# A transformer layer with gated sequence mixing and a 32-expert MoE

A Trainium2 kernel in Tile, and a series of changes to it. Each change is traced through the code, then its result is given.

The kernel normalises 256 tokens, mixes them along the sequence, routes them to 32 experts and normalises the sum into the output. Experts are handled in 16 pairs: `gather` collects up to 64 tokens per expert by matmul, `hidden` and `outputs` multiply by weights streamed into a ring of `slot` tiles, and `scatter` adds the gated rows into `acc`. PSUM is split by tag into four `"h"`, two `"m"` and two `"y"` banks. Data dependencies and slot releases are tracked automatically, and `in_order` and `tc.issue_after` add edges that fix the order on one engine. Experts with more than 64 tokens are served by a conditional loop at the end.

## The inputs

The reference program's inputs, by name, type and shape:

~~~text
x: float32 [1, 256, 1024]
positions: int32 [1, 256]
ln_in_g: float32 [1024]
ln_in_b: float32 [1024]
w_in: float32 [1, 1024, 3088]
gla_gate_w: float32 [1, 16, 256]
gla_gate_b: float32 [1, 256]
gla_norm_g: float32 [1, 128]
ret_norm_g: float32 [1, 512]
ret_norm_b: float32 [1, 512]
w_out: float32 [1, 1024, 1024]
ln1_g: float32 [1, 1024]
ln1_b: float32 [1, 1024]
router_w: float32 [1, 1024, 32]
router_b: float32 [1, 32]
moe_w1: float32 [1, 32, 1024, 2048]
moe_b1: float32 [1, 32, 2048]
moe_w2: float32 [1, 32, 1024, 1024]
moe_b2: float32 [1, 32, 1024]
ln2_g: float32 [1, 1024]
ln2_b: float32 [1, 1024]
~~~

## The kernel

This version passes the check below. Parts that the changes do not touch are left out, as marked.

~~~python
import math
from contextlib import ExitStack
import numpy as np
import concourse.bass as bass
import concourse.tile as tile
from concourse import mybir
from concourse.bass import ds
from concourse.masks import make_identity
from concourse._compat import with_exitstack
F32 = mybir.dt.float32
F32R = mybir.dt.float32r
I32 = mybir.dt.int32
U8 = mybir.dt.uint8
AF = mybir.ActivationFunctionType
ALU = mybir.AluOpType
AX = mybir.AxisListType
P = 128
D = 1024
S = 256
KC = D // P
NT = S // P
CH = 64
NCH = S // CH
E = 32
CAP = 64
EPS = 1e-5
ALPHA = 2.0 ** 0.25
BIG = 3.0e38
SIGM = "sigmoid_and_others"
WARM = (10, 8, 6)
WARM2 = 10
NS = 20
WH, WL = 3, 2
TRIG = "trig_and_small"
EXPLN = "natural_log_exp_and_others"
GIN, BIN, G1, B1, G2, B2, RG, RB, GG, IVF, SGN, NROW = 0, 8, 16, 24, 32, 40, 48, 52, 56, 57, 58, 59
@with_exitstack
def tile_layer(ctx: ExitStack, tc: tile.TileContext, x, positions, rows_d, bc_d, gate_d, w_in, wglr_d,
               w_out, rw_d, router_b, bias_d, moe_w1, moe_w2, out):
    nc = tc.nc
    V, A, G, T = nc.vector, nc.scalar, nc.gpsimd, nc.tensor
    def pool(stack, name, bufs=1, **kw):
        return stack.enter_context(tc.tile_pool(name=name, bufs=bufs, **kw))
    const = pool(ctx, "const")
    slots_pool = pool(ctx, "slots")
    psum = pool(ctx, "psum", bufs=2, space=bass.MemoryType.PSUM)
    late = ctx.enter_context(ExitStack())
    hl = pool(late, "hl", side="right")
    def bank(tag, name):
        return psum.tile([P, 512], F32, tag=tag, name=name, bufs=4 if tag == "h" else 2)
    def slot(i, name, dt=F32):
        if i == NS:
            return const.tile([P, 2048], dt, tag="tokA", name=name)
        return slots_pool.tile([P, 2048], dt, tag=f"s{i}", name=name)
    def cut(tl, sizes, kinds):
        res_, at = [], 0
        for n, kd in zip(sizes, kinds):
            v = tl[:, at:at + n]
            at += n
            res_.append(v if kd is None else v.rearrange(kd[0], **kd[1]))
        assert at <= 2048
        return res_
    CT = ("p (c t) -> p c t", dict(c=2))
    def granule(i, src, k, n, name):
        g = slot(i, name).rearrange("p (k n) -> p k n", k=k)
        nc.sync.dma_start(g, src.rearrange("(k p) n -> p k n", p=P))
        return g
    def preload(table, after):
        with tc.issue_after(after.ins):
            A.preload_act_table_set(table)
    xt = const.tile([P, NT, D], F32, name="xt", tag="tokA")
    for t in range(NT):
        (nc.scalar if t else nc.sync).dma_start(xt[:, t, :], x[0, t * P:(t + 1) * P, :])
    gb0 = slot(10, "ln_in").rearrange("p (a n) -> p a n", a=2)
    nc.scalar.dma_start(gb0[0:1], bc_d.rearrange("(o a) n -> o a n", o=1))
    s19 = slot(19, "misc")
    rotq, rotk, gatew, glrT, scan, upf, rows, w_glr = cut(
        s19, (512, 512, 256, 256, 128, 128, 128, 128),
        (CT, CT, None, None, None, None, None, ("p (k n) -> p k n", dict(k=KC))))
    gatew, glrT = gatew[0:48], glrT[0:48]
    s18 = slot(18, "rscore")
# ... lines 82 to 84 left out
    def w_cols(c0, name, sl):
        return [granule(sl[kh], wi[kh * 512:(kh + 1) * 512, c0:c0 + 512], 4, 512, f"{name}{kh}") for kh in range(2)]
    w_gqk = w_cols(0, "w_gqk", (0, 1))
    nc.sync.dma_start(rows[:NROW], rows_d)
    nc.sync.dma_start(posi, positions.to_broadcast([P, S]))
    nc.sync.dma_start(w_glr, wglr_d.rearrange("p (k n) -> p k n", k=KC))
    nc.sync.dma_start(gatew[0:32], gate_d)
    nc.sync.dma_start(gatew[32:48], gate_d[0:16])
    A.preload_act_table_set(EXPLN)
    ident = const.tile([P, P], F32, name="ident")
    make_identity(nc, ident)
    G.memset(scan, 1.0 / 16.0)
    G.affine_select(out=scan, in_=scan, compare_op=ALU.is_ge, fill=0.0, base=0,
# ... lines 98 to 103 left out
    up = const.tile([P, P], U8, name="up")
    G.tensor_copy(up, upf)
    ones = const.tile([P, P], F32, name="ones")
    G.memset(ones, 1.0)
    G.memset(glrT[0:32], 1.0)
    s17 = slot(17, "gscore")
    sg, ang, turns = cut(s17, (1536, 256, 256), (("p (b h i) -> p b h i", dict(b=3, h=4)), None, None))
    G.memset(sg[CH:P, 0:2, :, 0:CH], 0.0)
    seats = const.tile([P, CAP], F32, name="seats")
    G.iota(seats, pattern=[[1, CAP]], base=1, channel_multiplier=0, allow_small_or_imprecise_dtypes=True)
    sel = const.tile([P, E], F32, name="sel")
    G.memset(sel, 0.0)
    for i in range(4):
        G.affine_select(out=sel, in_=sel, compare_op=ALU.not_equal, fill=1.0, base=-32 * i,
                        pattern=[[-1, E]], channel_multiplier=1)
    lx = const.tile([P, NT, E + 4], F32, name="lx")
    G.memset(lx[:, :, E:], BIG)
    warm = bank("y", "warm")
    def keep_warm(n, after=None):
        with tc.issue_after(after.ins) if after else ExitStack():
            for _ in range(n):
                T.transpose(warm[:, 0:P], ident, ident)
    keep_warm(WARM[0])
    spreads = {}
    for q in range(2):
        for a in range(2):
            spreads[a, q] = bank("h", f"gb0{a}{q}")
            spread_ = T.matmul(spreads[a, q], ones[0:1, :], gb0[0:1, a, q * 512:(q + 1) * 512], start=True, stop=True)
    keep_warm(WARM[1], spread_)
    def small(name, n, tag, dt=F32):
        return const.tile([P, n], dt, name=name, tag=f"{tag}{n}", bufs=2)
    def newton(y, w, ve, vh=None):
        if vh is not None:
            V.scalar_tensor_tensor(w, y, vh, y, op0=ALU.mult, op1=ALU.mult)
        else:
            V.tensor_mul(w, y, y)
            V.scalar_tensor_tensor(w, w, -0.5, ve, op0=ALU.mult, op1=ALU.mult)
        return V.scalar_tensor_tensor(y, w, 1.5, y, op0=ALU.add, op1=ALU.mult)
    rstd_exp = []
    def rstd_act(var, name, after=None):
        vh, y, w = (small(name + q, 1, q) for q in ("_v", "_y", "_w"))
        V.tensor_scalar(vh, var, -0.5, -0.5 * EPS, op0=ALU.mult, op1=ALU.add)
        A.activation(y, vh, AF.Ln, scale=-2.0)
        rstd_exp.append(A.activation(y, y, AF.Exp, scale=-0.5))
        with tc.issue_after(after().ins) if after else ExitStack():
            newton(y, w, None, vh)
        return y
    def rstd_dve(var, n, name):
        ve, y, w = (small(name + q, n, q) for q in ("_v", "_y", "_w"))
        V.tensor_scalar(ve, var, EPS, None, op0=ALU.add)
        V.tensor_scalar(y.bitcast(I32), ve.bitcast(I32), -0.5, 1597463007.0, op0=ALU.mult, op1=ALU.add)
        for _ in range(3):
            newton(y, w, ve)
        return y
    def stats_tiles(name):
        return (const.tile([P, 2, 6], F32, name=name + "_st", tag="lnst", bufs=2),
                const.tile([P, 2], F32, name=name + "_mv", tag="lnmv", bufs=2))
    highs, lows = [], []
    def split(src, k, n, name, into=None, eng=V):
        if into is None:
            into = (hl.tile([P, 512], F32R, name=name + "_h", tag="wh", bufs=WH),
                    hl.tile([P, 512], F32R, name=name + "_l", tag="wl", bufs=WL))
        hi, lo = (v[:, 0:k * n].rearrange("p (k n) -> p k n", k=k) for v in into)
        with tc.issue_after(first_h.ins) if len(highs) == 2 else ExitStack():
            highs.append(A.activation(hi, src, AF.Copy))
        lows.append(eng.tensor_sub(lo, src, hi.bitcast(F32)))
        return hi, lo
    hTh, hTl = (slot(i, nm, F32R).rearrange("p (q t k s) -> p q t k s", q=2, t=NT, k=4) for i, nm in ((11, "hTh"), (12, "hTl")))
    res = const.tile([P, NT, D], F32, name="res")
    mvs, rs, lasts = [], [], {}
    def centred(t, q):
        qs = slice(q * 512, (q + 1) * 512)
        with tc.issue_after(lasts["n"].ins) if q else ExitStack():
            return V.scalar_tensor_tensor(res[:, t, qs], xt[:, t, qs], mvs[t][:, 0:1], spreads[0, q], op0=ALU.subtract, op1=ALU.mult)
    for t in range(NT):
        st, mv = stats_tiles(f"ln0_{t}")
        for i in range(2):
            V.bn_stats(st[:, i, :], xt[:, t, i * 512:(i + 1) * 512])
        V.bn_aggr(mv, st)
        mvs.append(mv)
        rs.append(rstd_act(mv[:, 1:2], f"ln0_{t}", lambda: centred(t, 0)))
    preload(TRIG, rstd_exp[-1])
    def stem(q):
        qs = slice(q * 512, (q + 1) * 512)
        for t in range(NT):
            with tc.issue_after(lasts["l"].ins) if q else ExitStack():
                lasts["n"] = V.scalar_tensor_tensor(res[:, t, qs], res[:, t, qs], rs[t], spreads[1, q], op0=ALU.mult, op1=ALU.add)
        for t in range(NT):
            pt = bank("m", f"phT{t}{q}").rearrange("p (k t) -> p k t", k=4)
            for k in range(4):
                c = 4 * q + k
                with tc.issue_after(lasts["p"].ins) if q else ExitStack():
                    lasts["t"] = T.transpose(pt[:, k, :], res[:, t, c * P:(c + 1) * P], ident)
            lasts["h"] = A.activation(hTh[:, q, t], pt, AF.Copy)
            lasts["l"] = V.tensor_sub(hTl[:, q, t], pt, hTh[:, q, t].bitcast(F32))
    stem(0)
    for t in range(NT):
        centred(t, 1)
    first_h = lasts["h"]
    keep_warm(WARM[2], lasts["t"])
    cols = const.tile([P, NROW], F32, name="cols")
    def columns():
        pc = bank("m", "pc")
        with tc.issue_after(lasts["p"].ins):
            T.transpose(pc[:, :NROW], rows[:NROW], ident[:NROW, :NROW])
        A.activation(cols, pc[:, :NROW], AF.Copy)
    def chunk(v, k, t=None):
        return v[:, k // 4, :, k % 4, :] if t is None else v[:, k // 4, t, k % 4, :]
    def proj_T(w, name, early=False):
        ps = [bank("h", f"p_{name}{j}").rearrange("p (c t) -> p c t", c=2) for j in range(2)]
        for kh in range(2):
            for j in range(2):
                for c in range(2):
                    c0 = j * 256 + c * P
                    hi, lo = split(w[kh][:, :, c0:c0 + P], 4, P, f"{name}{j}{kh}{c}", eng=G if early and not (kh or j) else V)
                    for i, (a, b) in enumerate(((hi, hTh), (lo, hTh), (hi, hTl))):
                        for k in range(4):
                            mm = T.matmul(ps[j][:, c, :].rearrange("p (t s) -> p t s", t=NT), a[:, k, :], chunk(b, 4 * kh + k),
                                     start=(kh == 0 and c == 0 and k == 0 and i == 0),
                                     stop=(kh == 1 and c == 1 and k == 3 and i == 2), skip_group_check=True)
                if early and not kh:
# ... lines 225 to 233 left out
    logs = hl.tile([P, 2048], F32, name="logs", tag="oTh")
# ... lines 235 to 249 left out
    MAGIC = 12582912.0
# ... lines 251 to 266 left out
    ghl = hl.tile([P, 512], F32R, name="glr_hl", tag="wh", bufs=WH)[:, 0:KC * 48].rearrange("p (k n) -> p k n", k=KC)
# ... lines 268 to 286 left out
    ends, eb, enb, edb = cut(hl.tile([P, 2048], F32, name="decays", tag="oTl"), (2 * NCH, 512, 512, 512),
# ... lines 288 to 309 left out
    def rotate(raw, rot):
        V.tensor_mul(rot, raw, cos[:, None, :].to_broadcast([P, 2, S]))
# ... lines 312 to 321 left out
    def decays():
        V.tensor_copy(ends, b4[:, :, CH - 1:CH])
        V.tensor_sub(edb.rearrange("p c (n s) -> p (c n) s", s=CH), ends.to_broadcast([P, 2 * NCH, CH]), b4)
        A.activation(enb, pb, AF.Exp, scale=-1.0)
        A.activation(eb, pb, AF.Exp)
        last_exp[0] = A.activation(edb, edb, AF.Exp)
    def own_keys():
        V.tensor_mul(kn, gkT, enb)
        A.activation(ka4[:, 1::2, :], kn4[:, 1::2, :], AF.Copy)
    def own_queries():
        V.tensor_mul(qe, gqT, eb)
        A.activation(qx[:, :, 0:CH], qe[:, :, P:P + CH], AF.Copy)
    def end_keys():
        V.tensor_mul(kd, gkT, edb)
        A.activation(ka4[:, 0::2, :], kd4[:, 0::2, :], AF.Copy)
        A.activation(kx[:, :, CH:P], kd[:, :, CH:P], AF.Copy)
    def cross():
        for c in range(2):
            V.tensor_scalar(kx[:, c, 0:CH], kd[:, c, 0:CH], eb[:, c, 2 * CH - 1:2 * CH], None, op0=ALU.mult)
            V.tensor_scalar(qx[:, c, CH:P], qe[:, c, P + CH:S], eb[:, c, 3 * CH - 1:3 * CH], None, op0=ALU.mult)
# ... lines 342 to 392 left out
    o = const.tile([P, NT, 8, P], F32, name="o", tag="tokA")
# ... lines 394 to 432 left out
    rbt = const.tile([P, E], F32, name="rbt")
# ... lines 434 to 436 left out
    rws = const.tile([P, 2, E], F32, name="rws")
    V.tensor_reduce(rws[:, 0, :], rwg.rearrange("p k e -> p e k"), axis=AX.X, op=ALU.add)
    V.tensor_reduce(rws[:, 1, :], rwb.rearrange("p k e -> p e k"), axis=AX.X, op=ALU.add)
    ncs = const.tile([P, E], F32, name="ncs")
    c0 = const.tile([P, E], F32, name="c0")
# ... lines 442 to 449 left out
    oTh = hl.tile([P, 2048], F32R, name="oTh").rearrange("p (c t) -> p c t", c=8)
    oTl = hl.tile([P, 2048], F32R, name="oTl").rearrange("p (c t) -> p c t", c=8)
# ... lines 452 to 472 left out
    def mix_unit(kk, n, parts, t):
        ts = slice(t * P, (t + 1) * P)
        for i, (a, b) in enumerate(((oTh, 0), (oTl, 0), (oTh, 1))):
            mm = T.matmul(pm[t][n], a[:, kk, ts], parts[b][:, 0, :], start=(kk == 0 and i == 0), stop=(kk == 7 and i == 2))
        return mm
# ... lines 478 to 489 left out
    mask = const.tile([P, NT, E], F32, name="mask")
    gate = const.tile([P, NT, E], F32, name="gate")
    pos = const.tile([P, NT, E], F32, name="pos")
    top = const.tile([P, NT, 8], F32, name="top")
# ... lines 494 to 496 left out
    chain = [None]
    def in_order(fn):
        with tc.issue_after(chain[0].ins) if chain[0] else ExitStack():
            mm = fn()
        chain[0] = mm or chain[0]
# ... lines 502 to 508 left out
            def turn(at=at, pt=banks[at // m]):
                for k in range(at, at + m, P):
                    last = T.transpose(pt[:, k:k + P], res[:, t, n * 512 + k:n * 512 + k + P], ident)
                done.append(A.activation(s1T[:, at:at + m], pt[:, at:at + m], AF.Copy))
                return last
            def logits(at=at):
                for k in range(at // P, (at + m) // P):
                    last = T.matmul(pls[:, t, :], s1T[:, k * P:(k + 1) * P], rwg[:, 4 * n + k, :],
                                    start=(t == 0 and n == 0 and k == 0), stop=(n == 1 and k == 3), skip_group_check=True)
                return last
# ... lines 519 to 537 left out
    def rank(t):
        for j in range(t + 1):
            mm = T.matmul(pk[:, t, :], upto if j == t else ones, mask[:, j, :], start=False, stop=(j == t), skip_group_check=True)
        V.tensor_mul(pos[:, t, :], pk[:, t, :], mask[:, t, :])
        return mm
    def unit(kk, n, t):
        in_order(lambda: mix_unit(kk, n, held[kk, n], t))
# ... lines 545 to 567 left out
    late.close()
    mp = pool(ctx, "mp", side="right", reuse_waits="tile")
    bt = mp.tile([P, 3, 512], F32R, name="bt")
    def load_biases():
        for a in range(3):
            bs = mp.tile([P, 512], F32, name=f"bs{a}", tag="glu", bufs=2)
# ... lines 574 to 583 left out
    def finish_routing():
# ... lines 585 to 587 left out
        most = const.tile([1, 1], F32, name="most")
        mosti = const.tile([1, 1], I32, name="mosti")
# ... lines 590 to 601 left out
    def gather(pos2, name, between=None):
        hot = mp.tile([P, NT, P], F32, name="hot" + name, tag="hot")
        xg = mp.tile([P, KC, P], F32, name="xg" + name, tag="xg")
        px = [bank("m", f"px{name}{kk}").rearrange("p (k s) -> p k s", k=4) for kk in range(2)]
        def tile_products(t):
            for c in range(KC):
                in_order(lambda: T.matmul(px[c // 4][:, c % 4, :], res[:, t, c * P:(c + 1) * P], hot[:, t, :],
                                          start=(t == 0 and c % 4 == 0), stop=(t == NT - 1 and c % 4 == 3), skip_group_check=True))
        for t in range(NT):
            if between and t:
                in_order(between)
            V.tensor_tensor(hot[:, t, :].rearrange("p (e s) -> p e s", e=2),
                            seats[:, None, :].to_broadcast([P, 2, CAP]),
                            pos2[:, t, :, None].to_broadcast([P, 2, CAP]), op=ALU.is_equal)
            tile_products(t)
        for c in range(KC):
            gs, bs = cols[:, G1 + c:G1 + c + 1], cols[:, B1 + c:B1 + c + 1]
            if c >= 4:
                lasts["xa"] = A.activation(xg[:, c, :], px[c // 4][:, c % 4, :], AF.Identity, bias=bs, scale=gs)
            else:
                lasts["xv"] = V.tensor_scalar(xg[:, c, :], px[c // 4][:, c % 4, :], gs, bs, op0=ALU.mult, op1=ALU.add)
        return hot, xg
    def pair_product(ps, lhs, k, ws, last=False, first=False):
        for i in range(2):
            in_order(lambda: T.matmul(ps[i * CAP:(i + 1) * CAP, :], lhs[:, k, i * CAP:(i + 1) * CAP], ws[i],
                                      start=first, stop=last, skip_group_check=True))
    def set_bias(ps, bsel, nb, at=0, last=False):
        r0 = 64 * (nb % 2)
        in_order(lambda: T.matmul(ps, bsel[r0:r0 + 64, :], bt[r0:r0 + 64, nb // 2, at:at + ps.shape[-1]], start=not last, stop=last,
                                  skip_group_check=True, tile_position=(r0, 0)))
    def selector(sel2, name):
        bsel = mp.tile([P, P], F32R, name="bsel" + name, tag="bsel")
        G.tensor_copy(bsel.rearrange("p (e s) -> p e s", e=2), sel2[:, :, None].to_broadcast([P, 2, CAP]))
        return bsel
    def hidden(xg, sel2, load, name, early=None, bias_last=False):
        bsel = selector(sel2, name)
        blocks = (0, 2, 1, 3)
        ps = [bank("h", f"ph{name}{b}") for b in blocks]
        if not bias_last:
            for j, b in enumerate(blocks):
                set_bias(ps[j], bsel, b)
        for k in range(KC):
            ws = [load("w1", i, k) for i in range(2)]
            for j, b in enumerate(blocks):
                pair_product(ps[j], xg, k, [w[:, b * 512:(b + 1) * 512] for w in ws], k == KC - 1 and not bias_last, k == 0 and bias_last)
            if k == 1 and early:
                early()
        if bias_last:
            for j, b in enumerate(blocks):
                set_bias(ps[j], bsel, b, last=True)
        turns_, sigs = zip(*(activate(hf, ps[2 * hf:2 * hf + 2], name) for hf in range(2)))
        return turns_, bsel, sigs[-1]
    def turned(turns_, name, tag="y", home=None):
        if home is None:
            aT = mp.tile([P, KC, P], F32, name="aT" + name, tag="aT")
            y = mp.tile([P, D], F32, name="y" + name, tag="y")
        else:
            aT, y = home[:, 0:D].rearrange("p (k s) -> p k s", k=KC), home[:, D:2 * D]
        for turn in turns_:
            turn(aT, tag)
        return aT, y
    last_act = [None]
    def activate(hf, ps, name):
        pglu, plin = ps
        glu = mp.tile([P, 512], F32, name=f"glu{name}{hf}", tag="glu", bufs=2)
        with tc.issue_after(last_act[0].ins) if hf else ExitStack():
            V.tensor_scalar(glu, pglu, 7.0, None, op0=ALU.min)
        sig = A.activation(pglu, glu, AF.Sigmoid, scale=1.702)
        V.tensor_scalar(plin, plin, 7.0, -7.0, op0=ALU.min, op1=ALU.max)
        V.tensor_mul(glu, glu, pglu)
        last_act[0] = V.scalar_tensor_tensor(glu, plin, 1.0, glu, op0=ALU.add, op1=ALU.mult)
        units = glu.rearrange("s (g p k) -> s g k p", g=2, k=2)
        def turn(aT, tag):
            pa = bank(tag, f"pa{name}{hf}").rearrange("p (k s) -> p k s", k=4)
            for k in range(4):
                in_order(lambda: T.transpose(pa[:, k, :], units[:, k // 2, k % 2, :], ident))
            A.activation(aT[:, hf * 4:hf * 4 + 4, :], pa, AF.Copy)
        return turn, sig
    def biased(bsel, name, tag="y"):
        py = [bank(tag, f"py{name}{n}") for n in range(2)]
        for n in range(2):
            set_bias(py[n], bsel, 4 + n)
        return py
    def outputs(aT, y, py, load, name, between=None):
        for g in range(4):
            ws = [load("w2", i, g) for i in range(2)]
            for k in range(2):
                for n in range(2):
                    pair_product(py[n], aT, 2 * g + k, [w.rearrange("p (k n) -> p k n", k=2)[:, k, n * 512:(n + 1) * 512] for w in ws],
                                 g == 3 and k == 1)
            if g == 1 and between:
                between()
        for n in range(2):
            A.activation(y[:, n * 512:(n + 1) * 512], py[n], AF.Copy)
        return y
    def gated(hot, gate2, name):
        hog = mp.tile([P, NT, P], F32, name="hog" + name, tag="hog")
        for t in range(NT):
            h_ = hot[:, t, :].rearrange("p (e s) -> p e s", e=2)
            G.tensor_tensor(hog[:, t, :].rearrange("p (e s) -> p e s", e=2), h_,
                            gate2[:, t, :, None].to_broadcast([P, 2, CAP]), op=ALU.mult)
        pg_ = bank("m", "pg" + name).rearrange("p (t s) -> p t s", t=4)
        for t in range(NT):
            in_order(lambda: T.transpose(pg_[:, t, :], hog[:, t, :], ident))
        gT = mp.tile([P, NT, P], F32, name="gT" + name, tag="gT", bufs=2)
        A.activation(gT, pg_[:, 0:NT, :], AF.Copy)
        return gT
    def row_slot(i, c_, name):
        rs = slot(i, name).rearrange("p (a n) -> p a n", a=2)
        nc.sync.dma_start(rs[0:1], rows_d[c_:c_ + 16, :].rearrange("(o a k) p -> o a (k p)", o=1, a=2))
        return rs
    def spread(row, tag, name):
        ps = bank(tag, name)
        in_order(lambda: T.matmul(ps, ones[0:1, :], row, start=True, stop=True))
        return ps
    st2 = const.tile([P, NT, 2, 6], F32, name="st2")
    mv2 = const.tile([P, NT, 2], F32, name="mv2")
    nmr2 = const.tile([P, 1], F32, name="nmr2")
    def scatter(y, gT, at, n, name, stats=False, tag="m", first=False):
        for t in range(NT):
            po = bank(tag, f"po{name}{at}{t}")
            in_order(lambda: T.matmul(po[:, 0:n], gT[:, t, :], y[:, at:at + n], start=True, stop=True))
            if first:
                V.tensor_copy(acc[:, t, at:at + n], po[:, 0:n])
            else:
                V.tensor_add(acc[:, t, at:at + n], acc[:, t, at:at + n], po[:, 0:n])
            if stats:
                V.bn_stats(st2[:, t, at // 512, :], acc[:, t, at:at + n])
    order = [5, 14, 17, 6, 7, 13, 16, 18, 19, 8, 9, NS, 0, 1, 11, 12, 10, 4, 3, 2, 15]
    ring = [s_ for s_ in order if s_ != NS]
    seq = [0]
    kept = None
    def next_slot():
        while True:
            i = seq[0]
            seq[0] += 1
            s_ = order[i] if i < len(order) else ring[(i - len(order)) % NS]
            if s_ != kept:
                return s_
    NP = E // 2
    hots, xgs = {}, {}
    def begin(p, between=None):
        hots[p], xgs[p] = gather(pos[:, :, 2 * p:2 * p + 2], f"_{p}", between)
    begin(0, lambda: rank(1))
    acc = None
    gb2 = None
    gTs, ys = {}, {}
    routed = []
    def gates(p):
        if p == 0:
            routed.append(finish_routing())
        gTs[p] = gated(hots[p], gate[:, :, 2 * p:2 * p + 2], f"_{p}")
    def finish(p):
        for n in range(2):
            scatter(ys[p], gTs[p], n * 512, 512, f"_{p}", tag="my"[n], first=(p == 0))
    def residual(rs):
        for n in range(2):
            ns = slice(n * 512, (n + 1) * 512)
            pg1, pb1 = (spread(rs[0:1, a, ns], "m", f"h1{n}{a}") for a in range(2))
            for t in range(NT):
                h1 = mp.tile([P, 512], F32, name=f"h1_{n}{t}", tag="glu", bufs=2)
                V.scalar_tensor_tensor(h1, res[:, t, ns], ALPHA, pg1, op0=ALU.mult, op1=ALU.mult)
                V.tensor_add(acc[:, t, ns], acc[:, t, ns], h1)
                V.scalar_tensor_tensor(acc[:, t, ns], pb1, ALPHA, acc[:, t, ns], op0=ALU.mult, op1=ALU.add)
    def gains(rs):
        for n in range(2):
            ns = slice(n * 512, (n + 1) * 512)
            for a in range(2):
                A.activation(rs[:, a, ns], spread(rs[0:1, a, ns], "m", f"gb2{a}{n}"), AF.Copy)
    def middle(p):
        if p == 0:
            gates(0)
            load_biases()
            return
        finish(p - 1)
        if p == 5:
            residual(row_slot(next_slot(), G1, "gb1"))
        if p == NP - 2:
            gains(gb2)
    def loader(p, name):
        def load(what, i, g):
            w = slot(next_slot(), f"{what}{name}{i}_{g}")
            if what == "w1":
                nc.sync.dma_start(w, moe_w1[0, 2 * p + i][g * P:(g + 1) * P, :])
            else:
                nc.sync.dma_start(w.rearrange("p (k n) -> p k n", k=2),
                                  moe_w2[0, 2 * p + i][g * 2 * P:(g + 1) * 2 * P, :].rearrange("(p k) n -> p k n", k=2))
            return w
        return load
    waiting = None
    for p in range(NP):
        nm = f"_{p}"
        load = loader(p, nm)
        if p:
            gates(p)
        if p == 1:
            acc = const.tile([P, NT, D], F32, name="acc", tag="tokA")
        if p == NP - 2:
            kept = next_slot()
            gb2 = row_slot(kept, G2, "gb2")
        def early():
            if p < NP - 1:
                middle(p)
            else:
                waiting[0:0] = turned(waiting.pop(0), waiting[-1], "m")
        turns_, bsel, last_sig = hidden(xgs[p], sel[:, 2 * p:2 * p + 2], load, nm, early=early, bias_last=(p == 0))
        if p + 1 < NP:
            begin(p + 1)
        if p < NP - 2:
            ys[p] = outputs(*turned(turns_, nm), biased(bsel, nm), load, nm)
        elif p == NP - 2:
            waiting = [turns_, biased(bsel, nm), load, nm]
    preload(EXPLN, last_sig)
    L = NP - 1
    aT, y = None, None
    both = []
    fused = [bank("m", f"fused{t}") for t in range(NT)]
    def between():
        both.extend(turned(turns_, nm, "h", slot(next_slot(), "ay_last")))
        for t in range(NT):
            in_order(lambda: T.matmul(fused[t], ident, acc[:, t, 512:D], start=True, stop=False, skip_group_check=True))
    ys[L - 1] = outputs(*waiting, between=between)
    aT, y = both
    y_old = ys[L - 1]
    py = biased(bsel, "_last", "h")
    cs = [slice(n * 512, (n + 1) * 512) for n in range(2)]
    for g in range(2):
        ws = [load("w2", i, g).rearrange("p (k n) -> p k n", k=2) for i in range(2)]
        for k in range(2):
            for n in range(2):
                pair_product(py[n], aT, 2 * g + k, [w[:, k, cs[n]] for w in ws])
        if g == 0:
            scatter(y_old, gTs[L - 1], 0, 512, "_old", tag="y")
            for t in range(NT):
                in_order(lambda: T.matmul(fused[t], gTs[L - 1][:, t, :], y_old[:, 512:D], start=False, stop=False, skip_group_check=True))
    loads = []
    for n in range(2):
        ws = [slot(next_slot(), f"w2{nm}{i}_c{n}").rearrange("p (k n) -> p k n", k=4) for i in range(2)]
        for g in range(2):
            for k in ((slice(0, 1), slice(1, 2)) if n and g else (slice(0, 2),)):
                for i in range(2):
                    src = moe_w2[0, 2 * L + i][(2 + g) * 2 * P:(3 + g) * 2 * P, cs[n]].rearrange("(p k) n -> p k n", k=2)
                    with tc.issue_after(loads[-1].ins) if loads else ExitStack():
                        loads.append(nc.sync.dma_start(ws[i][:, 2 * g:2 * g + 2, :][:, k, :], src[:, k, :]))
        for k in range(4):
            if n and k == 2:
                scatter(y, gTs[L], 0, 512, "_last", stats=True, tag="y")
            pair_product(py[n], aT, 4 + k, [w[:, k, :] for w in ws], k == 3)
        A.activation(y[:, cs[n]], py[n], AF.Copy)
    for t in range(NT):
        in_order(lambda: T.matmul(fused[t], gTs[L][:, t, :], y[:, 512:D], start=False, stop=True, skip_group_check=True))
        V.bn_stats(st2[:, t, 1, :], fused[t])
    done_slot = next_slot()
    pz = [bank("h", f"pz{n}") for n in range(2)]
    for n in range(2):
        in_order(lambda: T.matmul(pz[n], ones[0:1, :], gb2[0:1, 1, cs[n]], start=True, stop=False, skip_group_check=True))
    warm2 = bank("y", "warm2")
    for _ in range(WARM2):
        in_order(lambda: T.transpose(warm2[:, 0:P], ident, ident))
    def norm_out(src, name):
        ob = slot(done_slot, "out" + name).rearrange("p (t n) -> p t n", t=NT)
        for t in (1, 0):
            V.bn_aggr(mv2[:, t, :], st2[:, t])
        ve, r = small("ln2_v" + name, 2, "_v"), small("ln2_y" + name, 2, "_y")
        last = V.tensor_scalar(ve, mv2[:, :, 1], EPS, None, op0=ALU.add)
        A.activation(r, ve, AF.Ln)
        A.activation(r, r, AF.Exp, scale=-0.5)
        u = slot(spare, "u" + name).rearrange("p (t n) -> p t n", t=NT)
        def after(fn):
            nonlocal last
            with tc.issue_after(last.ins):
                last = fn()
        def centre(t, n):
            after(lambda: V.scalar_tensor_tensor(u[:, t, cs[n]], src(t, n), mv2[:, t, 0:1], gb2[:, 0, cs[n]], op0=ALU.subtract, op1=ALU.mult))
        centre(1, 0)
        after(lambda: newton(r, small("ln2_w" + name, 2, "_w"), ve))
        dg = mp.tile([P, P], F32, name="dg" + name, tag="bsel")
        A.activation(dg, ident, AF.Copy, scale=r[:, 1:2])
        centre(1, 1)
        for n in range(2):
            in_order(lambda: T.matmul(pz[n], dg, u[:, 1, cs[n]], start=False, stop=True, skip_group_check=True))
            lasts["out"] = A.activation(ob[:, 1, cs[n]], pz[n], AF.Copy)
            nc.sync.dma_start(out[0, P:2 * P, cs[n]], ob[:, 1, cs[n]])
        for n in range(2):
            centre(0, n)
            after(lambda: V.scalar_tensor_tensor(ob[:, 0, cs[n]], u[:, 0, cs[n]], r[:, 0:1], gb2[:, 1, cs[n]], op0=ALU.mult, op1=ALU.add))
            nc.sync.dma_start(out[0, 0:P, cs[n]], ob[:, 0, cs[n]])
    spare = next_slot()
    norm_out(lambda t, n: fused[t] if n else acc[:, t, cs[0]], "")
    with tc.issue_after(lasts["out"].ins):
        for t in range(NT):
            A.activation(acc[:, t, 512:D], fused[t], AF.Copy)
    count = nc.values_load(routed[0][0:1, 0:1], min_val=0, max_val=S)
    w1r = moe_w1[0].rearrange("e d n -> (e d) n")
    w2r = moe_w2[0].rearrange("e d n -> (e d) n")
    free = [s_ for s_ in ring if s_ not in (kept, done_slot, spare)]
    chain[0] = None
    with tc.If(count > CAP):
        for r in range(1, S // CAP):
            V.tensor_scalar(pos, pos, -float(CAP), None, op0=ALU.add)
            with tc.For_i(0, NP, 1) as p:
                nm = f"_r{r}"
                chain[0] = None
                hot, xg = gather(pos[:, :, 0:2], nm)
                gT = gated(hot, gate[:, :, 0:2], nm)
                at_ = [0]
                def load(what, i, g):
                    w = slot(free[at_[0] % len(free)], f"{what}{nm}{i}_{g}")
                    at_[0] += 1
                    if what == "w1":
                        nc.sync.dma_start(w, w1r[ds(p * (2 * D) + (i * D + g * P), P), :])
                    else:
                        nc.sync.dma_start(w.rearrange("p (k n) -> p k n", k=2),
                                          w2r[ds(p * (2 * D) + (i * D + g * 2 * P), 2 * P), :].rearrange("(p k) n -> p k n", k=2))
                    return w
                turns_, bsel, _ = hidden(xg, sel[:, 0:2], load, nm)
                y = outputs(*turned(turns_, nm), biased(bsel, nm), load, nm)
                for n in range(2):
                    scatter(y, gT, n * 512, 512, nm)
                for tl in (pos, gate, sel):
                    tmp = mp.tile([P, NT, E], F32, name="turn", tag="hog")
                    tmp = tmp if tl is not sel else tmp[:, 0, :]
                    V.tensor_copy(tmp[..., 0:E - 2], tl[..., 2:E])
                    V.tensor_copy(tmp[..., E - 2:E], tl[..., 0:2])
# ... lines 926 to 935 left out
_OUT = (1, S, D)
def _laid_out(i):
    f = np.float32
    inv_freq = f(1) / (f(10000) ** np.linspace(0, 1, 32, dtype=f))
    rows = np.concatenate([np.asarray(v).reshape(-1) for v in (
        i['ln_in_g'], i['ln_in_b'], i['ln1_g'], i['ln1_b'], i['ln2_g'], i['ln2_b'], i['ret_norm_g'], i['ret_norm_b'], i['gla_norm_g'],
        np.tile(inv_freq, 4), np.tile(np.repeat(f([-1, 1]), 32), 2))]).reshape(NROW, P)
# ... lines 943 to 955 left out
def kernel(**inputs):
# ... lines 957 to 960 left out
    for name, a in _laid_out(inputs).items():
        a = np.ascontiguousarray(a)
        arrays[f"in_{name}_dram"] = a
        args.append(nc.dram_tensor(f"in_{name}_dram", a.shape, mybir.dt.from_np(a.dtype), kind="ExternalInput").ap())
    args.append(nc.dram_tensor("out_0_dram", _OUT, F32, kind="ExternalOutput").ap())
# ... lines 966 to 970 left out
~~~

## The check

Each version is built for the chip and then run in the instruction-level simulator with its race detector on. The run must end, and the outputs must be finite and agree with the reference within bounds. A version can fail by a data race (a PSUM bank conflict among them), a semaphore race, a deadlock, NaN or inf, wrong values, a read of memory that it has not written, or a refusal by the build. The simulator fills memory that was never written with NaN and refuses most reads of bytes that still belong to an earlier tile. Tile gives a tile its slot at its first write; tiles of one tag take their slots in the order in which the code first writes them, while other ready work may be reordered; a deadlock over slots is found when the kernel is built.

## Change 1, to the kernel above

~~~diff
--- before.py
+++ after.py
@@ -880,7 +880,7 @@
         centre(1, 1)
         for n in range(2):
             in_order(lambda: T.matmul(pz[n], dg, u[:, 1, cs[n]], start=False, stop=True, skip_group_check=True))
-            lasts["out"] = A.activation(ob[:, 1, cs[n]], pz[n], AF.Copy)
+            A.activation(ob[:, 1, cs[n]], pz[n], AF.Copy)
             nc.sync.dma_start(out[0, P:2 * P, cs[n]], ob[:, 1, cs[n]])
         for n in range(2):
             centre(0, n)
@@ -888,9 +888,8 @@
             nc.sync.dma_start(out[0, 0:P, cs[n]], ob[:, 0, cs[n]])
     spare = next_slot()
     norm_out(lambda t, n: fused[t] if n else acc[:, t, cs[0]], "")
-    with tc.issue_after(lasts["out"].ins):
-        for t in range(NT):
-            A.activation(acc[:, t, 512:D], fused[t], AF.Copy)
+    for t in range(NT):
+        A.activation(acc[:, t, 512:D], fused[t], AF.Copy)
     count = nc.values_load(routed[0][0:1, 0:1], min_val=0, max_val=S)
     w1r = moe_w1[0].rearrange("e d n -> (e d) n")
     w2r = moe_w2[0].rearrange("e d n -> (e d) n")
~~~

The change drops the `tc.issue_after(lasts["out"].ins)` edge around the two scalar-engine copies of `fused[t]` into `acc[:, t, 512:D]` and no longer records `lasts["out"]`. Two things are to be checked: whether data dependencies alone order those copies correctly against every other access to `fused[t]` and `acc`, and whether no remaining code reads `lasts["out"]`.

`fused[t]` gets its last write from the matmul of `gTs[L][:, t, :]` with `stop=True`. `V.bn_stats(st2[:, t, 1, :], fused[t])` and, through `src(t, n)`, `centre(t, 1)` then read it, and both are traced before the copies. A copy therefore waits for that matmul by its read, and accesses of one bank by two engines are serialized by the tracking.

The copies write columns 512 to 1023 of `acc`. The last earlier access there is `T.matmul(fused[t], ident, acc[:, t, 512:D], start=True, stop=False, skip_group_check=True)`, a product the same bank's final sum follows. `norm_out` reads `acc[:, t, cs[0]]`, columns 0 to 511, which are disjoint. The next user, `scatter` in the `For_i` body, is traced afterwards and waits for the copy. Every needed edge is a data edge, so the copies are ordered without the removed one.

The key `"out"` was assigned in `norm_out` and read by `with tc.issue_after(lasts["out"].ins):`. The diff deletes that assignment and that read together, so no printed lookup is left without its key.

Verdict: it passes the check.

Result: the version passed the check.

## Change 2, on top of change 1

This one passes the check and is taken as given; a later change starts from it.

~~~diff
--- before.py
+++ after.py
@@ -28,7 +28,7 @@
 BIG = 3.0e38
 SIGM = "sigmoid_and_others"
 WARM = (10, 8, 6)
-WARM2 = 10
+WARM2 = 14
 NS = 20
 WH, WL = 3, 2
 TRIG = "trig_and_small"
~~~

## Change 3, on top of change 2

~~~diff
--- before.py
+++ after.py
@@ -863,8 +863,8 @@
         for t in (1, 0):
             V.bn_aggr(mv2[:, t, :], st2[:, t])
         ve, r = small("ln2_v" + name, 2, "_v"), small("ln2_y" + name, 2, "_y")
-        last = V.tensor_scalar(ve, mv2[:, :, 1], EPS, None, op0=ALU.add)
-        A.activation(r, ve, AF.Ln)
+        last = V.tensor_scalar(ve, mv2[:, :, 1], -0.5, -0.5 * EPS, op0=ALU.mult, op1=ALU.add)
+        A.activation(r, ve, AF.Ln, scale=-2.0)
         A.activation(r, r, AF.Exp, scale=-0.5)
         u = slot(spare, "u" + name).rearrange("p (t n) -> p t n", t=NT)
         def after(fn):
~~~

The change makes `ve` in `norm_out` hold -0.5 times the sum of variance and `EPS`, and gives the `AF.Ln` activation a scale of -2.0. Two things are to be checked: whether `newton(r, ..., ve)` receives in `ve` the quantity that its branch without `vh` expects, and whether `AF.Ln` still takes the logarithm of variance plus `EPS`.

`norm_out` calls `newton(r, small("ln2_w" + name, 2, "_w"), ve)` without `vh`, so the second branch runs. It sets `w` to `y*y`, then to `w * -0.5 * ve`, and returns `(w + 1.5) * y`. With v for variance plus `EPS`, that is y(1.5 − 0.5·v·y²) only if `ve` holds v itself.

The new `V.tensor_scalar` leaves −0.5·v in `ve`. The branch then forms w = y² · (−0.5) · (−0.5·v) = 0.25·v·y². The place is broken: the factor −0.5 is applied twice, since the form with −0.5·v belongs to the `vh` branch.

The activation multiplies its input by the scale before the function, as the Trainium skill states in "ScalarE: Activation LUTs". −2.0 · (−0.5·v) = v, so `AF.Ln` still gets v, and `AF.Exp` with scale −0.5 gives y = v^(−1/2). This place holds, and v·y² is 1. The Newton step then returns (0.25 + 1.5)·y = 1.75·y where 1.0·y is due. Both users, `dg` for row tile 1 and `r[:, 0:1]` for row tile 0, scale the normalised rows by 1.75, so the output is wrong in both row tiles.

Verdict: it gives wrong values.

Result: the version gave wrong values.

~~~text
output 0 (1, 256, 1024): relative error 7.486e-01 (under 2e-2 is asked for); farthest at (0, 42, 280): 22.640758514404297 for 12.833284378051758
~~~

## Change 4, to the kernel above

~~~diff
--- before.py
+++ after.py
@@ -70,9 +70,10 @@
             A.preload_act_table_set(table)
     xt = const.tile([P, NT, D], F32, name="xt", tag="tokA")
     for t in range(NT):
-        (nc.scalar if t else nc.sync).dma_start(xt[:, t, :], x[0, t * P:(t + 1) * P, :])
+        nc.sync.dma_start(xt[:, t, :], x[0, t * P:(t + 1) * P, :])
     gb0 = slot(10, "ln_in").rearrange("p (a n) -> p a n", a=2)
-    nc.scalar.dma_start(gb0[0:1], bc_d.rearrange("(o a) n -> o a n", o=1))
+    for a in range(2):
+        nc.sync.dma_start(gb0[:, a, :], bc_d[a:a + 1, :].to_broadcast([P, D]))
     s19 = slot(19, "misc")
     rotq, rotk, gatew, glrT, scan, upf, rows, w_glr = cut(
         s19, (512, 512, 256, 256, 128, 128, 128, 128),
~~~

The change issues both `xt` loads on `nc.sync` and fills `gb0` by two DMAs that broadcast each row of `bc_d` to all partitions. Two things are to be checked: whether `bc_d[a:a + 1, :].to_broadcast([P, D])` matches `gb0[:, a, :]` in shape and order, and whether the `spreads` matmuls still read the intended rows from `gb0[0:1]`.

`gb0` is a `[P, 2048]` slot seen as `p (a n)` with `a=2`, so `gb0[:, a, :]` is 128 × 1024. The replaced load read `bc_d` as `"(o a) n -> o a n"` with `o=1` into `gb0[0:1]`, so `bc_d` is 2 × 1024. `bc_d[a:a + 1, :]` is one row of 1024, and `to_broadcast([P, D])` repeats it over 128 partitions with the columns in order. Shapes agree. A DMA source may name an element repeatedly, as the Trainium skill states in "DMA: Bandwidth & Descriptors", and the destination names each element once.

The `spreads` matmuls read `gb0[0:1, a, q * 512:(q + 1) * 512]`. Partition 0 of half `a` now holds row `a` of `bc_d`, exactly what the single load put there. Each matmul has a data dependency on the DMA of its half, so it waits for that DMA's completion whichever queue issued it.

The two `xt` loads write `xt[:, 0, :]` and `xt[:, 1, :]`, which are disjoint, and each reader of a half waits for its own load. Sharing `nc.sync` changes their queue and time of issue, not what they write.

Verdict: it passes the check.

Result: the version passed the check.

## Change 5, on top of change 4

~~~diff
--- before.py
+++ after.py
@@ -27,7 +27,7 @@
 ALPHA = 2.0 ** 0.25
 BIG = 3.0e38
 SIGM = "sigmoid_and_others"
-WARM = (10, 8, 6)
+WARM = (12, 24, 5)
 WARM2 = 10
 NS = 20
 WH, WL = 3, 2
@@ -49,9 +49,13 @@
     def bank(tag, name):
         return psum.tile([P, 512], F32, tag=tag, name=name, bufs=4 if tag == "h" else 2)
     def slot(i, name, dt=F32):
+        if i == NS + 1:
+            return pair_room(name, dt)
         if i == NS:
             return const.tile([P, 2048], dt, tag="tokA", name=name)
         return slots_pool.tile([P, 2048], dt, tag=f"s{i}", name=name)
+    def pair_room(name, dt=F32):
+        return mp.tile([P, 2056], dt, tag="ay", name=name)[:, 0:2048]
     def cut(tl, sizes, kinds):
         res_, at = [], 0
         for n, kd in zip(sizes, kinds):
@@ -120,17 +124,12 @@
     lx = const.tile([P, NT, E + 4], F32, name="lx")
     G.memset(lx[:, :, E:], BIG)
     warm = bank("y", "warm")
-    def keep_warm(n, after=None):
+    def keep_warm(n, after=None, src=None):
         with tc.issue_after(after.ins) if after else ExitStack():
             for _ in range(n):
-                T.transpose(warm[:, 0:P], ident, ident)
-    keep_warm(WARM[0])
-    spreads = {}
-    for q in range(2):
-        for a in range(2):
-            spreads[a, q] = bank("h", f"gb0{a}{q}")
-            spread_ = T.matmul(spreads[a, q], ones[0:1, :], gb0[0:1, a, q * 512:(q + 1) * 512], start=True, stop=True)
-    keep_warm(WARM[1], spread_)
+                last = T.transpose(warm[:, 0:P], ident if src is None else src, ident)
+        return last
+    keep_warm(WARM[1], keep_warm(WARM[0]), xt[:, 0, 0:P])
     def small(name, n, tag, dt=F32):
         return const.tile([P, n], dt, name=name, tag=f"{tag}{n}", bufs=2)
     def newton(y, w, ve, vh=None):
@@ -175,7 +174,7 @@
     def centred(t, q):
         qs = slice(q * 512, (q + 1) * 512)
         with tc.issue_after(lasts["n"].ins) if q else ExitStack():
-            return V.scalar_tensor_tensor(res[:, t, qs], xt[:, t, qs], mvs[t][:, 0:1], spreads[0, q], op0=ALU.subtract, op1=ALU.mult)
+            return V.scalar_tensor_tensor(res[:, t, qs], xt[:, t, qs], mvs[t][:, 0:1], gb0[:, 0, qs], op0=ALU.subtract, op1=ALU.mult)
     for t in range(NT):
         st, mv = stats_tiles(f"ln0_{t}")
         for i in range(2):
@@ -188,7 +187,7 @@
         qs = slice(q * 512, (q + 1) * 512)
         for t in range(NT):
             with tc.issue_after(lasts["l"].ins) if q else ExitStack():
-                lasts["n"] = V.scalar_tensor_tensor(res[:, t, qs], res[:, t, qs], rs[t], spreads[1, q], op0=ALU.mult, op1=ALU.add)
+                lasts["n"] = V.scalar_tensor_tensor(res[:, t, qs], res[:, t, qs], rs[t], gb0[:, 1, qs], op0=ALU.mult, op1=ALU.add)
         for t in range(NT):
             pt = bank("m", f"phT{t}{q}").rearrange("p (k t) -> p k t", k=4)
             for k in range(4):
@@ -634,19 +633,28 @@
         bsel = mp.tile([P, P], F32R, name="bsel" + name, tag="bsel")
         G.tensor_copy(bsel.rearrange("p (e s) -> p e s", e=2), sel2[:, :, None].to_broadcast([P, 2, CAP]))
         return bsel
-    def hidden(xg, sel2, load, name, early=None, bias_last=False):
+    def hidden(xg, sel2, load, name, within=None, bias_last=False, head=0):
         bsel = selector(sel2, name)
         blocks = (0, 2, 1, 3)
         ps = [bank("h", f"ph{name}{b}") for b in blocks]
-        if not bias_last:
-            for j, b in enumerate(blocks):
+        ws = {}
+        def product(k, j):
+            b = blocks[j]
+            if k == 0 and not bias_last:
                 set_bias(ps[j], bsel, b)
+            if k not in ws:
+                ws[k] = [load("w1", i, k) for i in range(2)]
+            pair_product(ps[j], xg, k, [w[:, b * 512:(b + 1) * 512] for w in ws[k]], k == KC - 1 and not bias_last, k == 0 and bias_last)
+        for jj in (range(2), range(2, 4)):
+            for k in range(head):
+                for j in jj:
+                    product(k, j)
         for k in range(KC):
-            ws = [load("w1", i, k) for i in range(2)]
-            for j, b in enumerate(blocks):
-                pair_product(ps[j], xg, k, [w[:, b * 512:(b + 1) * 512] for w in ws], k == KC - 1 and not bias_last, k == 0 and bias_last)
-            if k == 1 and early:
-                early()
+            if k >= head:
+                for j in range(4):
+                    product(k, j)
+            if within and k in within:
+                within[k]()
         if bias_last:
             for j, b in enumerate(blocks):
                 set_bias(ps[j], bsel, b, last=True)
@@ -654,10 +662,8 @@
         return turns_, bsel, sigs[-1]
     def turned(turns_, name, tag="y", home=None):
         if home is None:
-            aT = mp.tile([P, KC, P], F32, name="aT" + name, tag="aT")
-            y = mp.tile([P, D], F32, name="y" + name, tag="y")
-        else:
-            aT, y = home[:, 0:D].rearrange("p (k s) -> p k s", k=KC), home[:, D:2 * D]
+            home = pair_room("ay" + name)
+        aT, y = home[:, 0:D].rearrange("p (k s) -> p k s", k=KC), home[:, D:2 * D]
         for turn in turns_:
             turn(aT, tag)
         return aT, y
@@ -800,12 +806,17 @@
         if p == NP - 2:
             kept = next_slot()
             gb2 = row_slot(kept, G2, "gb2")
-        def early():
-            if p < NP - 1:
-                middle(p)
-            else:
+        within = {1: lambda: middle(p)}
+        if p == NP - 1:
+            fused = []
+            def hold():
+                fused.extend(bank("m", f"fused{t}") for t in range(NT))
+                for t in range(NT):
+                    in_order(lambda: T.matmul(fused[t], ident, acc[:, t, 512:D], start=True, stop=False, skip_group_check=True))
+            def turn_waiting():
                 waiting[0:0] = turned(waiting.pop(0), waiting[-1], "m")
-        turns_, bsel, last_sig = hidden(xgs[p], sel[:, 2 * p:2 * p + 2], load, nm, early=early, bias_last=(p == 0))
+            within = {3: turn_waiting, 6: hold}
+        turns_, bsel, last_sig = hidden(xgs[p], sel[:, 2 * p:2 * p + 2], load, nm, within=within, bias_last=(p == 0), head=3 if p == NP - 1 else 0)
         if p + 1 < NP:
             begin(p + 1)
         if p < NP - 2:
@@ -816,11 +827,8 @@
     L = NP - 1
     aT, y = None, None
     both = []
-    fused = [bank("m", f"fused{t}") for t in range(NT)]
     def between():
         both.extend(turned(turns_, nm, "h", slot(next_slot(), "ay_last")))
-        for t in range(NT):
-            in_order(lambda: T.matmul(fused[t], ident, acc[:, t, 512:D], start=True, stop=False, skip_group_check=True))
     ys[L - 1] = outputs(*waiting, between=between)
     aT, y = both
     y_old = ys[L - 1]
~~~

The change replaces `spreads` by `gb0`, puts `aT` and `y` in one `"ay"` tile, reorders the last pair's first products, and opens `fused` inside `hidden`. Two things are to be checked: whether both `"m"` banks are free for `fused` at `hold` and unneeded by others afterwards, and whether each `"ay"` tile's last reader is traced before the next `turned` writes.

The last `"m"` requests are, in order, two `px` tiles in `begin(15)`, one in `gates(15)`, two `pa` tiles of `turn_waiting` at `k == 3`, and `fused` at `k == 6`. The tag has two bufs, so `fused` takes the `pa` banks. Each `pa` is read only by its `A.activation` into `aT`, traced earlier. Afterwards `between`, `biased(bsel, "_last", "h")` and `pz` use `"h"`, and the scatters and `warm2` use `"y"`; in the printed lines `"m"` returns only in the conditional loop, after `fused` is copied out. `acc[:, t, 512:D]` gets its last addition from `finish(13)` in `middle(14)`, so `hold` reads the sum through pair 13, and pairs 14 and 15 are added in `fused` itself.

`mp` gives `"ay"` one buffer. For p up to 13, the `y` of pair p is last read by `finish(p)`, at `k == 1` of `hidden` for pair p+1, before that pair's `turned`. Pair 14 turns inside `hidden` for pair 15, after `finish(13)`. Pair 15 uses the slot `"ay_last"`, and the products reading `y_old` precede the loop's `turned`.

`gb0` replaces `spreads` soundly: the two broadcast DMAs filled all 128 partitions. In the reordered `hidden`, `product` still runs each bank's `set_bias` before its first product, and `ws` keeps each loaded weight pair for the later calls.

Verdict: it passes the check.

Result: the version passed the check.

## Change 6, on top of change 5

~~~diff
--- before.py
+++ after.py
@@ -27,7 +27,7 @@
 ALPHA = 2.0 ** 0.25
 BIG = 3.0e38
 SIGM = "sigmoid_and_others"
-WARM = (12, 24, 5)
+WARM = (10, 8, 6)
 WARM2 = 10
 NS = 20
 WH, WL = 3, 2
@@ -696,7 +696,7 @@
                 for n in range(2):
                     pair_product(py[n], aT, 2 * g + k, [w.rearrange("p (k n) -> p k n", k=2)[:, k, n * 512:(n + 1) * 512] for w in ws],
                                  g == 3 and k == 1)
-            if g == 1 and between:
+            if g == 0 and between:
                 between()
         for n in range(2):
             A.activation(y[:, n * 512:(n + 1) * 512], py[n], AF.Copy)
@@ -734,8 +734,8 @@
                 V.tensor_add(acc[:, t, at:at + n], acc[:, t, at:at + n], po[:, 0:n])
             if stats:
                 V.bn_stats(st2[:, t, at // 512, :], acc[:, t, at:at + n])
-    order = [5, 14, 17, 6, 7, 13, 16, 18, 19, 8, 9, NS, 0, 1, 11, 12, 10, 4, 3, 2, 15]
-    ring = [s_ for s_ in order if s_ != NS]
+    order = [5, 14, 17, 6, 7, 13, 16, 18, 19, 8, 9, NS, 0, 1, 11, NS + 1, 12, 10, 4, 3, 2, 15]
+    ring = [s_ for s_ in order if s_ < NS]
     seq = [0]
     kept = None
     def next_slot():
~~~

The change restores `WARM`, calls `between` after `g == 0`, and adds `NS + 1` to `order` so that one weight load uses the `"ay"` room. Two things are to be checked: whether that weight's last product precedes the first `turned` write to `"ay"`, and whether `between` at its earlier point can obtain its `"h"` banks and the `ay_last` slot.

`order` now has `NS + 1` at index 15. `hidden` for pair 0 makes 8 × 2 = 16 `w1` loads, so index 15 is reached within it, and `slot` returns `pair_room(name, dt)`, whose 2048 columns fit one `w1` block. The products reading that block are in the same `hidden`, with `k` ending at 7. The first `turned` write to `"ay"` copies `pa`, whose transposes stand in the `in_order` chain behind every `w1` product of pair 0. That write therefore follows every product that reads the block. `ring` keeps only `s_ < NS`, so the room is drawn once.

At `g == 0` the four `"h"` banks last belonged to pair 15's `ps`. Their last users are the vector and scalar instructions of `activate`, traced inside `hidden`, and none waits for a `w2` product. `between` can thus obtain two of them.

`kept` leaves 19 ring slots. Before `"ay_last"` come 2 `w2` draws of pair 14 and 16 `w1` draws of pair 15, so its slot was drawn 19 earlier, for pair 14's final `w1` block. That block's products end in `hidden` for pair 14, so no later product holds the slot.

Verdict: it passes the check.

Result: the version passed the check.

## Change 7, to the kernel above

~~~diff
--- before.py
+++ after.py
@@ -187,7 +187,7 @@
         qs = slice(q * 512, (q + 1) * 512)
         for t in range(NT):
             with tc.issue_after(lasts["l"].ins) if q else ExitStack():
-                lasts["n"] = V.scalar_tensor_tensor(res[:, t, qs], res[:, t, qs], rs[t], spreads[1, q], op0=ALU.mult, op1=ALU.add)
+                lasts["n"] = V.scalar_tensor_tensor(res[:, t, qs], res[:, t, qs], rs[t], gb0[:, 1, qs], op0=ALU.mult, op1=ALU.add)
         for t in range(NT):
             pt = bank("m", f"phT{t}{q}").rearrange("p (k t) -> p k t", k=4)
             for k in range(4):
~~~

The change makes `stem` take its additive operand from `gb0[:, 1, qs]` in SBUF in place of the PSUM bank `spreads[1, q]`. Two things are to be checked: whether all 128 partitions of `gb0[:, 1, qs]` have been written when `stem` reads them, and whether the `spreads[1, q]` banks, now without that reader, are still released to later `"h"` tiles.

`gb0` is `slot(10, "ln_in")`, a `[P, 2048]` tile seen as two halves of 1024. Its load is `nc.scalar.dma_start(gb0[0:1], bc_d.rearrange("(o a) n -> o a n", o=1))`, which writes partition 0 only. The kernel spreads that row by matmul: `ones[0:1, :]` against `gb0[0:1, a, ...]` puts it on 128 partitions of `spreads[a, q]`.

`stem(0)` at `t = 0` now reads `gb0[:, 1, 0:512]`, partitions 0 to 127. One of them was loaded, and the other 127 hold bytes this tile never wrote. The dependency on the DMA orders the read after the load, but the load covers 1 of 128 rows. The place is broken at this first vector instruction of `stem`. On a chip those 127 rows would add whatever lay in the slot.

Each `spreads[1, q]` bank still has one accessor, its matmul. A tile's release depends on its recorded accessors, so the bank is free for a later `"h"` tile once that matmul completes. This place holds, but the uninitialised read in `stem` comes regardless.

Verdict: it reads memory that it has not written, or goes out of bounds.

Result: the version read memory that it had not written, or went out of bounds.

~~~text
RuntimeError: Attempt to read data for sbuf tensor ln_in_70 (id: 7) accessed memory that's partially uninitialized
~~~
